# A change to a kernel

A Trainium2 kernel in Tile. Each change is traced through the code before it is run; then its result is given, and at the end why.

## The inputs

From the reference program:

~~~python
D_MODEL = 2048
BATCH = 1
SEQ = 256
DEPTH = 1
N_FOX_HEADS = 8
FOX_HEAD_DIM = D_MODEL // 16
FOX_WIDTH = N_FOX_HEADS * FOX_HEAD_DIM
N_MLSTM_HEADS = 4
MLSTM_V_DIM = D_MODEL // 8
MLSTM_QK_DIM = MLSTM_V_DIM // 2
MLSTM_WIDTH = N_MLSTM_HEADS * MLSTM_V_DIM
MLSTM_QK_WIDTH = N_MLSTM_HEADS * MLSTM_QK_DIM
MIX_WIDTH = FOX_WIDTH + MLSTM_WIDTH
CONV_WIDTH = 4
D_FF = ((8 * D_MODEL // 3 + 255) // 256) * 256
Q_BLOCK = 128
MLSTM_CHUNK = 64
N_ADA = 9
ALPHA = (2 * DEPTH) ** 0.25
BETA = (8 * DEPTH) ** -0.25
LN_EPS = 1e-5
COL_FOX_Q = 0
COL_FOX_K = COL_FOX_Q + FOX_WIDTH
COL_FOX_V = COL_FOX_K + FOX_WIDTH
COL_FOX_F = COL_FOX_V + FOX_WIDTH
COL_MLSTM_Q = COL_FOX_F + N_FOX_HEADS
COL_MLSTM_K = COL_MLSTM_Q + MLSTM_QK_WIDTH
COL_MLSTM_V = COL_MLSTM_K + MLSTM_QK_WIDTH
COL_MLSTM_I = COL_MLSTM_V + MLSTM_WIDTH
COL_MLSTM_F = COL_MLSTM_I + N_MLSTM_HEADS
COL_MLSTM_O = COL_MLSTM_F + N_MLSTM_HEADS
IN_WIDTH = COL_MLSTM_O + MLSTM_WIDTH
_drawn_inputs = setup_inputs
def setup_inputs(seed: int = 0) -> dict:
    key = jax.random.key(seed)
    ks = jax.random.split(key, 24)
    f32 = jnp.float32
    def nrm(k, shape, s):
        return jax.random.normal(k, shape, f32) * s
    D = D_MODEL
    return {
        'x': nrm(ks[0], (BATCH, SEQ, D), 1.0),
        'c': nrm(ks[1], (BATCH, D), 1.0),
        'w_ada': nrm(ks[2], (DEPTH, D, N_ADA * D), 0.1 * D ** -0.5),
        'b_ada': nrm(ks[3], (DEPTH, N_ADA * D), 0.01),
        'ffn1_w_in': nrm(ks[4], (DEPTH, D, 2 * D_FF), D ** -0.5),
        'ffn1_w_out': nrm(ks[5], (DEPTH, D_FF, D), BETA * D_FF ** -0.5),
        'ln1_g': 1.0 + nrm(ks[6], (DEPTH, D), 0.05),
        'ln1_b': nrm(ks[7], (DEPTH, D), 0.02),
        'w_in': nrm(ks[8], (DEPTH, D, IN_WIDTH), D ** -0.5),
        'fox_f_bias': jnp.linspace(1.0, 6.0, N_FOX_HEADS, dtype=f32)[None, :] + nrm(ks[9], (DEPTH, N_FOX_HEADS), 0.1),
        'mlstm_conv_w': nrm(ks[10], (DEPTH, CONV_WIDTH, 2 * MLSTM_QK_WIDTH), CONV_WIDTH ** -0.5),
        'mlstm_conv_b': nrm(ks[11], (DEPTH, 2 * MLSTM_QK_WIDTH), 0.02),
        'mlstm_i_bias': nrm(ks[12], (DEPTH, N_MLSTM_HEADS), 0.1),
        'mlstm_f_bias': jnp.linspace(3.0, 6.0, N_MLSTM_HEADS, dtype=f32)[None, :] + nrm(ks[13], (DEPTH, N_MLSTM_HEADS), 0.1),
        'mlstm_norm_g': 1.0 + nrm(ks[14], (DEPTH, MLSTM_WIDTH), 0.05),
        'w_out': nrm(ks[15], (DEPTH, MIX_WIDTH, D), BETA * MIX_WIDTH ** -0.5),
        'ln2_g': 1.0 + nrm(ks[16], (DEPTH, D), 0.05),
        'ln2_b': nrm(ks[17], (DEPTH, D), 0.02),
        'ffn2_w_in': nrm(ks[18], (DEPTH, D, 2 * D_FF), D ** -0.5),
        'ffn2_w_out': nrm(ks[19], (DEPTH, D_FF, D), BETA * D_FF ** -0.5),
        'ln3_g': 1.0 + nrm(ks[20], (DEPTH, D), 0.05),
        'ln3_b': nrm(ks[21], (DEPTH, D), 0.02),
    }
def setup_inputs(seed=0):
    import zlib
    import numpy as np
    out = dict(_drawn_inputs(seed))
    spreads = {}
    factors = {'b_ada': 5.098,
     'mlstm_conv_b': 7.331,
     'mlstm_i_bias': 200.0,
     'mlstm_norm_g': 6.076,
     'ln2_b': 2.802,
     'ln3_b': 2.772}
    for name, (base, spread) in spreads.items():
        noise = np.random.default_rng([zlib.crc32(name.encode()), seed]).standard_normal(out[name].shape)
        drawn = base * np.exp(spread * noise) if base else spread * noise
        out[name] = __import__('jax').numpy.asarray(drawn.astype(out[name].dtype))
    for name, factor in factors.items():
        out[name] = (out[name] * factor).astype(out[name].dtype)
    return out
~~~

## The kernel

This version passes the check below. Parts that the changes do not touch are left out, as marked.

~~~python
from contextlib import ExitStack, contextmanager
import concourse.bass as bass
import concourse.tile as tile
from concourse import mybir
from concourse._compat import with_exitstack
F32 = mybir.dt.float32
F32R = mybir.dt.float32r
AF = mybir.ActivationFunctionType
ALU = mybir.AluOpType
AX = mybir.AxisListType
PSUM = bass.MemoryType.PSUM
P = 128
T = 256
D = 2048
KD = D // P
DFF = 5632
KF = DFF // P
ALPHA = 2.0 ** 0.25
EPS = 1e-5
NFH = 8
NMH = 4
MV = 256
C_FQ, C_FK, C_FV = 0, 1024, 2048
C_MQ, C_MK, C_MV, C_MO = 3080, 3592, 4104, 5136
QK_SCALE = 128.0 ** -0.5
NEG = -1.0e30
# ... lines 27 to 34 left out
):
    nc = tc.nc
    V, S, G_, PE, SP = nc.vector, nc.scalar, nc.gpsimd, nc.tensor, nc.sync
    cst = ctx.enter_context(tc.tile_pool(name="cst", bufs=1))
    wp = ctx.enter_context(tc.tile_pool(name="wp", bufs=1))
    def gap(pool, nbytes, name):
        pool.tile([P, nbytes // 4], F32, tag=name, name=name)
    wp.tile([P, 4, 520], F32, tag="raw", bufs=3, name="raw_place")
    gap(wp, 320, "gap_hi")
    wp.tile([P, 1024], F32R, tag="hi", bufs=6, name="hi_place")
    wp.tile([P, 10], F32, tag="sums", bufs=4, name="sums_place")
    wp.tile([P, 2, 3], F32, tag="nm", bufs=4, name="nm_place")
    wp.tile([P, 1024], F32R, tag="lo", bufs=6, name="lo_place")
    ap = ctx.enter_context(tc.tile_pool(name="ap", bufs=1))
    sm = ctx.enter_context(tc.tile_pool(name="sm", bufs=2))
    pm = ctx.enter_context(tc.tile_pool(name="pm", bufs=5, space=PSUM))
    pa = ctx.enter_context(tc.tile_pool(name="pa", bufs=3, space=PSUM))
    def mm_tile(name):
        return pm.tile([P, 512], F32, tag="mm", name=name)
    def aux_tile(name):
        return pa.tile([P, 512], F32, tag="aux", name=name)
    ident = cst.tile([P, P], F32, name="ident")
# ... lines 57 to 59 left out
    tri = ap.tile([P, 2 * P], F32, tag="ahi", name="tri")
# ... lines 61 to 63 left out
    trir = cst.tile([P, 2 * P], F32R, name="trir")
# ... lines 65 to 67 left out
    crow = ap.tile([KD, P], F32, tag="alo", name="crow")
    SP.dma_start(crow, c[0].rearrange("(k p) -> k p", p=P))
    res = cst.tile([P, 2, D], F32, name="res")
    for a in range(2):
        SP.dma_start(res[:, a, :], x[0, a * P:(a + 1) * P, :])
    csil = cst.tile([P, KD], F32, name="csil")
# ... lines 74 to 76 left out
    bcol = cst.tile([P, 9, KD], F32, name="bcol")
    mhalf = cst.tile([P, 8], F32, name="mhalf")
    G_.memset(mhalf, -0.5)
    def load_bcol():
        brow = ap.tile([72, 2, P], F32, tag="ahi", name="brow")
        SP.dma_start(brow, b_ada[0].rearrange("(h r p) -> r h p", h=2, p=P))
        bps = aux_tile("bps")
        for i in range(2):
            PE.transpose(bps[:, i * 72:(i + 1) * 72], brow[:, i, :], ident[:72, :72])
        V.tensor_copy(bcol.rearrange("p v k -> p (v k)"), bps[:, :144])
        for v in (1, 4, 7):
            V.tensor_scalar_add(bcol[:, v, :], bcol[:, v, :], 1.0)
    gbias = cst.tile([P, 16], F32, name="gbias")
    hcol = cst.tile([P, 8, 6], F32, name="hcol")
    def load_mixer_smalls():
        hrow = ap.tile([6, 1024], F32, tag="acc", name="hrow")
# ... lines 93 to 106 left out
    def pinned():
        with ExitStack() as s:
            for i in pin.values():
                s.enter_context(tc.issue_after(i))
            yield
    def split(src, hi, lo):
        S.copy(hi, src)
        return V.tensor_tensor(out=lo, in0=src, in1=hi.bitcast(F32), op=ALU.subtract)
    scsh = cst.tile([P, 9, KD], F32, name="scsh")
    gate = cst.tile([P, D], F32, name="gate")
    def pair_cols(v, j):
        return w_ada[0, :, v * D:(v + 2) * D].rearrange("k (v n) -> k v n", v=2)[:, :, j * 512:(j + 1) * 512]
    def ada_acc(acc, raw, k):
        if k == 0:
            V.tensor_scalar_mul(acc, raw, csil[:, k:k + 1])
        else:
            V.scalar_tensor_tensor(out=acc, in0=raw, scalar=csil[:, k:k + 1], in1=acc,
                                   op0=ALU.mult, op1=ALU.add)
    def ada_split(acc, tag):
        ahi = ap.tile([P, 512], F32R, tag="ahi", name=f"ahi{tag}")
        alo = ap.tile([P, 512], F32R, tag="alo", name=f"alo{tag}")
        split(acc, ahi, alo)
        return ahi, alo
    def ada_sum(parts, tag):
        bc = aux_tile(f"bc{tag}")
        for i in range(2):
            PE.matmul(bc, onesr, parts[i], start=i == 0, stop=i == 1)
        return bc
    def ada_pair(v, js):
        for j in js:
            src = pair_cols(v, j)
            acc = ap.tile([P, 2, 512], F32, tag="acc", name=f"acc{v}_{j}")
            for k in range(KD):
                raw = ap.tile([P, 2, 512], F32, tag="araw", bufs=2, name=f"ar{v}_{j}_{k}")
# ... lines 141 to 143 left out
            for i in range(2):
# ... lines 145 to 148 left out
                dg = ap.tile([P, 4, P], F32, tag="alo", name=f"dg{v}_{j}_{i}")
# ... lines 150 to 154 left out
    def ada_gate(v, s):
        for j in range(2):
            c0 = v * D + j * 1024
            acc = ap.tile([P, 1024], F32, tag="acc", name=f"acc{v}_{j}")
            for k in range(KD):
                raw = ap.tile([P, 1024], F32, tag="araw", bufs=2, name=f"ar{v}_{j}_{k}")
# ... lines 161 to 175 left out
    PAUSE = 1
    def ada_queue(*parts):
        def gen():
            for p in parts:
                yield from p
                parts_done[0] += 1
                yield PAUSE
        ada_left["g"] = gen()
    parts_done = [0]
    owed = [0]
    def pump(n):
        owed[0] += n
        while owed[0] >= 1:
            with pinned():
                got = next(ada_left["g"], 0)
            if got is PAUSE:
                break
            owed[0] -= 1
    def need(n):
        while parts_done[0] < n and next(ada_left["g"], 0) != 0:
            owed[0] = 0
    def rsqrt(dst, vv):
        n = vv.shape[-1]
        gap(sm, n * 4, f"rq{n}")
        G_.tensor_tensor(out=dst, in0=vv, in1=mhalf[:, :n], op=ALU.pow)
    def together(*gens):
        gens = list(gens)
        while gens:
            gens = [g for g in gens if next(g, 0) is None]
    def row_std(mv, rs, st):
        V.bn_aggr(mv, st)
        yield
        V.tensor_scalar_add(mv[:, 1:2], mv[:, 1:2], EPS)
        yield
        rsqrt(rs, mv[:, 1:2])
        yield
    def small(n, tag, name):
        return (wp if tag == "sums" else sm).tile([P, n], F32, tag=tag, bufs=4, name=name)
    def stat_tile(tag):
        return sm.tile([P, 4, 6], F32, tag="st", bufs=6, name=f"st_{tag}")
    seq = [0]
    def ntag():
        seq[0] += 1
        return str(seq[0])
    def modulate_both(v, j, rs, xT):
        xf = npool.tile([P, 4, T], F32, tag="xf", name=f"xf{ntag()}")
# ... lines 222 to 242 left out
    def modulate_tile(v, a, k0, nk, rs, xT, xs=None, on_v=False):
        ts_ = slice(a * P, (a + 1) * P)
        n = npool.tile([P, nk * P], F32, tag="n", bufs=2, name=f"n_{ntag()}")
# ... lines 246 to 255 left out
        xf = npool.tile([P, nk, P], F32, tag="xf" if xs is None else "xe", bufs=2 if xs is None else 6,
# ... lines 257 to 268 left out
        hi, lo = (x[:, k0:k0 + nk, ts_] for x in xT)
        S.copy(hi, xf)
        yield
        yield V.tensor_tensor(out=lo, in0=xf, in1=hi.bitcast(F32), op=ALU.subtract)
    def new_xT(tag):
        return (xp.tile([P, KD, T], F32R, name=f"xhi_{tag}"), xp.tile([P, KD, T], F32R, name=f"xlo_{tag}"))
    def load_w(src, nk, w, name, by_parts=False, behind=None, into=None):
        raw = wp.tile([P, nk, w], F32, tag="raw", bufs=3, name=f"raw_{name}")
# ... lines 277 to 280 left out
        for q in range(nk // h):
# ... lines 282 to 293 left out
            hi = wp.tile([P, h, w], F32R, tag="hi", bufs=6, name=f"hi_{name}{q}")
            lo = wp.tile([P, h, w], F32R, tag="lo", bufs=6, name=f"lo_{name}{q}")
# ... lines 296 to 301 left out
    def mm3(o, ah, al, bh, bl, start, stop):
        PE.matmul(o, ah, bh, start=start, stop=False)
        PE.matmul(o, ah, bl, start=False, stop=False)
        PE.matmul(o, al, bh, start=False, stop=stop)
    def cols_form_a(src, c0, outs, xT, name, npump, halves=(0, 1)):
        xhi, xlo = xT
        for kh in halves:
            for k8, hi, lo in load_w(src[kh * 1024:(kh + 1) * 1024, c0:c0 + 256], 8, 256, f"{name}_{kh}"):
                k = kh * 8 + k8
                for f in range(2):
                    fs = slice(f * P, (f + 1) * P)
                    mm3(outs[f], hi[:, fs], lo[:, fs], xhi[:, k, :], xlo[:, k, :],
                        k == 8 * halves[0], k == 8 * halves[-1] + 7)
            npump()
    def ffn_in(w, xT, hT, j0, tag, npump):
        for j in range(j0, DFF // 256):
            ps = [mm_tile(f"gu_{tag}{j}_{f}") for f in range(2)]
            for gu in range(2):
                last = gu and j == DFF // 256 - 1
                cols_form_a(w, gu * DFF + j * 256, [p[:, gu * T:(gu + 1) * T] for p in ps], xT,
                            f"{tag}i{j}_{gu}", (lambda: None) if last else npump)
            for f in range(2):
                sg = sm.tile([P, T], F32, tag="sg", bufs=2, name=f"sg_{tag}{j}_{f}")
                S.activation(sg, ps[f][:, :T], AF.Silu)
                pin["h"] = V.tensor_tensor(out=hT[:, 2 * j + f, :], in0=sg, in1=ps[f][:, T:], op=ALU.mult).ins
        for _ in range(2):
            npump()
    def out_proj(w, rows, nk, tag, npump, finish, before=None, turned=False, spare=None):
        st = [stat_tile(f"{tag}{a}") for a in range(2)]
        nheld = 4 if spare else 3
        col = 0
        late = []
        def catch_up(n):
            while n and late:
                if next(late[0], 0) == 0:
                    late.pop(0)
                else:
                    n -= 1
        for width in (1024, 512, 512):
            nb, kn = width // 512, 2048 // width
            nu = nk // kn
            us = list(range(nu))
            if turned:
                us = us[nu // 2:] + us[nu // 4:nu // 2] + us[:nu // 4]
            ps = {(a, b): mm_tile(f"o_{tag}{col}{a}{b}") for b in range(nb) for a in range(2)}
            lastg = col + width == D
            held = []
            def products(a, args):
                ts_ = slice(a * P, (a + 1) * P)
                for k, hh, hl, hi, lo in args:
                    for b in range(nb):
                        mm3(ps[a, b], hh[:, ts_], hl[:, ts_], hi[:, b * 512:(b + 1) * 512],
                            lo[:, b * 512:(b + 1) * 512], k == us[0] * kn, k == us[-1] * kn + kn - 1)
            def add_up(a, ps=ps, col=col, bs=range(nb)):
                for b in bs:
                    cs = slice(col + b * 512, col + (b + 1) * 512)
                    r = res[:, a, cs]
                    V.tensor_tensor(out=ps[a, b], in0=ps[a, b], in1=gate[:, cs], op=ALU.mult)
                    yield
                    V.scalar_tensor_tensor(out=r, in0=r, scalar=ALPHA, in1=ps[a, b],
                                           op0=ALU.mult, op1=ALU.add)
                    yield
                    V.bn_stats(st[a][:, col // 512 + b, :], r)
                    yield
# ... lines 366 to 389 left out
            if lastg:
                catch_up(99)
                finish(lambda a: products(a, held), add_up, st)
            else:
                col += width
    def ln_params(g, b, tag):
        lg = lnp.tile([P, D], F32, tag="lg", name=f"lg_{tag}")
        lb = lnp.tile([P, D], F32, tag="lb", name=f"lb_{tag}")
        SP.dma_start(lg, g.to_broadcast([P, D]))
        SP.dma_start(lb, b.to_broadcast([P, D]))
        return lg, lb
# ... lines 401 to 440 left out
    def boundary(add_up, st, lgb, v, tag, xT, entry, nk, raws):
# ... lines 442 to 446 left out
        def w_hi():
            k = len(ws)
            hi = wp.tile([P, 1024], F32R, tag="hi", bufs=6, name=f"hi_{tag}e{k}")
            S.copy(hi, raws[k // 2][:, k % 2, :])
            ws.append((k, hi, wp.tile([P, 1024], F32R, tag="lo", bufs=6, name=f"lo_{tag}e{k}")))
        def w_lo(k):
            V.tensor_tensor(out=ws[k][2], in0=raws[k // 2][:, k % 2, :], in1=ws[k][1].bitcast(F32), op=ALU.subtract)
# ... lines 454 to 526 left out
            def first(a, j):
                r = res[:, a, j * 1024:(j + 1) * 1024]
                V.scalar_tensor_tensor(out=r, in0=r, scalar=mv[a][:, 0:1], in1=lgb[0][:, j * 1024:(j + 1) * 1024],
                                       op0=ALU.subtract, op1=ALU.mult)
            def second(a, c0, c1):
                r = res[:, a, c0:c1]
                V.scalar_tensor_tensor(out=r, in0=r, scalar=rs[a], in1=lgb[1][:, c0:c1], op0=ALU.mult, op1=ALU.add)
                SP.dma_start(out[0, a * P:(a + 1) * P, c0:c1], r)
# ... lines 535 to 547 left out
        def split_products(a, k, hi, lo, start, stop):
            ts_ = slice(a * P, (a + 1) * P)
            for b in range(2):
                bs = slice(b * 512, (b + 1) * 512)
                mm3(ps[a, b], xT[0][:, k, ts_], xT[1][:, k, ts_], hi[:, bs], lo[:, bs], start, stop)
# ... lines 553 to 566 left out
    def entry_of(load, got, u0, u1):
        for u in range(u0, u1):
            got[u] = []
            for item in load(u):
                got[u].append(item)
                yield
    R_F, R_IN, R_OUT, R_MX, R_A, R_B = 1.25, 1.2, 1, 1.42, 1.05, .6
    NP = 2
    right = dict(side="right")
    def at(rate):
        return lambda: pump(rate)
    NE = 24
    class Rows:
        def __init__(self, early, late):
            self.parts = early, late
        def __getitem__(self, key):
            p, f, t = key
            a, b = (f.start, f.stop) if isinstance(f, slice) else (f, f + 1)
            assert b <= NE or a >= NE
            r = self.parts[a >= NE][p, a % NE if a < NE else a - NE:b if b <= NE else b - NE, t]
            return r if isinstance(f, slice) else r[:, 0, :]
    hp = tc.alloc_tile_pool(name="hp1", bufs=1)
    h_late = hp.tile([P, KF - NE, T], F32, name="hT1b")
    h0 = [hp.tile([P, 2, T], F32R, name=f"h0_{i}") for i in range(2)]
    hp_early = tc.alloc_tile_pool(name="hp1e", bufs=1)
    hT = Rows(hp_early.tile([P, NE, T], F32, name="hT1a"), h_late)
    ep = tc.alloc_tile_pool(name="ep1", bufs=1)
    xp = tc.alloc_tile_pool(name="xp1", bufs=1, **right)
    npool = tc.alloc_tile_pool(name="np1", bufs=1, **right)
    xT = new_xT("f1")
    W1 = ffn1_w_in[0]
    def first_columns(j, acc, mb, ws, shifts=None):
        cps = aux_tile(f"cp{j}"), mm_tile(f"cq{j}")
        def column(q):
            cp = cps[q % 2][:, q:q + 2]
            qs = slice(q * P, (q + 1) * P)
            for v in range(2):
                if shifts is None:
                    PE.matmul(cp[:, v:v + 1], acc[:, v, qs], ones[:, 0:1], start=True, stop=True)
                elif v:
                    PE.matmul(cp[:, 1:2], acc[:, qs], ones[:, 0:1], start=True, stop=True)
                else:
                    PE.matmul(cp[:, 0:1], shifts[:, qs], ones[0:1, 0:1], start=True, stop=True)
            k = 4 * j + q
            V.tensor_tensor(out=scsh[:, 0:2, k:k + 1], in0=cp.unsqueeze(2), in1=bcol[:, 0:2, k:k + 1], op=ALU.add)
# ... lines 612 to 623 left out
    def first_ada0(ws):
        src = pair_cols(0, 0)
        acc = gate[:, :512]
        part = mm_tile("row0")
        shifts = ap.tile([P, 2, 512], F32, tag="acc", name="shifts")[0:1, 0, :]
        spots = [hT[:, 4 * i:4 * i + 4, :].rearrange("p f t -> p (f t)") for i in range(KF // 4)] + [gate[:, 1024:]]
        spots = [r.rearrange("p (v n) -> p v n", v=2) for r in spots]
        for k in range(KD):
            if k in (12, 13):
                raw = ap.tile([P, 2, 512], F32, tag="araw", bufs=2, name=f"ar0_0_{k}")
            elif k == 14:
                next(ws)
                raw = ep.tile([P, 2, 512], F32, tag="aw", name=f"ar0_0_{k}")
# ... lines 637 to 654 left out
    def first_ada(j):
        src = pair_cols(0, j)
        if j % 2:
            acc = ap.tile([P, 2, 512], F32, tag="acc", name=f"acc0_{j}")
        else:
            acc = gate[:, :1024].rearrange("p (v n) -> p v n", v=2)
        for k in range(KD):
            where, tag, n = (ep, "aw", 1) if k % 3 == 2 else (ap, "araw", 2)
            raw = where.tile([P, 2, 512], F32, tag=tag, bufs=n, name=f"ar0_{j}_{k}")
# ... lines 664 to 677 left out
    NS = 12
    def first_part(f0, f1):
        if f0 < KF:
            return hT[:, f0:f1, :]
        return gate[:, 1024 + (f0 - KF) * T:1024 + (f1 - KF) * T].rearrange("p (f t) -> p f t", t=T)
    def first_w(j, i):
        c0 = (i % 2) * DFF + i // 2 * 512
        for k, hi, lo in load_w(W1[j * 512:(j + 1) * 512, c0:c0 + 512], 4, 512, f"s{j}_{i}",
                                not i + j):
            yield 4 * j + k, hi, lo
    def first_in(j, i, ws):
# ... lines 689 to 697 left out
        for b, ps in enumerate(pss):
# ... lines 699 to 704 left out
            if j == 3 and gu:
                for f in range(f0, f0 + 2):
                    sg = sm.tile([P, T], F32, tag="sg", bufs=2, name=f"sgs{f}")
# ... lines 708 to 710 left out
    def ws_halves():
        it = first_w(0, 0)
        for _ in range(2):
            ws.extend(next(it) for _ in range(2))
            yield
# ... lines 716 to 739 left out
                    s.enter_context(tc.issue_after(x_cast[0]))
                    s.enter_context(tc.issue_after(pin["x"]))
                first_in(j, i, ws if i + j == 0 else first_w(j, i))
            for _ in range((2, 1, 2, 1, 2, 2, 1, 2, 1, 2, 1, 0)[i] if j < 3 else i not in (4, 9, 11)):
                with pinned():
                    next(fa, 0)
            if j == 3 and i > 2:
                pump(R_F)
    npool.release()
    ep.release()
    ffn_in(W1, xT, hT, NS, "f1", at(R_IN))
    xp.release()
    lnp = tc.alloc_tile_pool(name="ln1", bufs=1, **right)
    lgb = ln_params(ln1_g, ln1_b, "1")
    for t in ("hhi", "hlo"):
        lnp.tile([P, 2, T], F32R, tag=t, bufs=6, name=f"{t}_place")
    gap(lnp, 320, "gap_h")
    need(1)
    W = w_in[0]
    def mo_raw(u):
        raw = wp.tile([P, 2, 1024], F32, tag="raw", bufs=3, name=f"raw_mo{u}")
        SP.dma_start(raw, W[u * 256:(u + 1) * 256, C_MO:C_MO + 1024].rearrange("(k p) n -> p k n", p=P))
        return raw
    def mo_load(u):
        for k, hi, lo in load_w(W[u * 256:(u + 1) * 256, C_MO:C_MO + 1024], 2, 1024, f"mo_{u}", u == 3):
            yield 2 * u + k, hi, lo
    ent = {}
    def finish1(products, add_up, st):
        need(2)
        products(0)
        products(1)
        ent["dead"].release()
        hp.release()
        ent["xp"] = tc.alloc_tile_pool(name="xp2", bufs=1)
        gap(ent["xp"], 544, "gap_x")
        ent["np"] = tc.alloc_tile_pool(name="np2", bufs=1)
        ent["f"] = (add_up, st)
    def h_rows(k):
        if first:
            hhi, hlo = first.pop()
        else:
            hhi = lnp.tile([P, 2, T], F32R, tag="hhi", bufs=6, name=f"hh{ntag()}")
            hlo = lnp.tile([P, 2, T], F32R, tag="hlo", bufs=6, name=f"hl{ntag()}")
        split(hT[:, k:k + 2, :], hhi, hlo)
        return [(hhi[:, q, :], hlo[:, q, :]) for q in range(2)]
    first = [h0]
    def dead_rows():
        hp_early.release()
        ent["dead"] = dp = tc.alloc_tile_pool(name="dead", bufs=1)
        his, los = ([dp.tile([P, 2, 512], F32R, name=f"d{x}{q}") for q in range(2)] for x in ("hi", "lo"))
        for i in range(2):
            first.append([dp.tile([P, 2, T], F32R, name=f"d{x}{i}") for x in ("hh", "hl")])
        return [(his[q], [los[q]]) for q in range(2)]
    out_proj(ffn1_w_out[0], h_rows, KF, "f1", at(R_OUT), finish1, spare=dead_rows)
    xp, npool = ent["xp"], ent["np"]
    xT = new_xT("mx")
    raws = [mo_raw(u) for u in range(3)]
    mow = {}
    fence, _, xs, ws = boundary(*ent["f"], lgb, 3, "1", xT, entry_of(mo_load, mow, 3, 6), KD, raws)
    lnp.release()
    def sigmoid_table():
        q = sm.tile([P, 1], F32, tag="rq1", name="rq_table")
        tc.keep_in_program_order(S.activation(q, mhalf[:, :1], AF.Sigmoid))
    mps = {(a, b): mm_tile(f"mo{a}{b}") for a in range(2) for b in range(2)}
    with tc.issue_after(fence.ins):
        cols_1024(raws, xs, ws, mow, mo_load, mps, xT, at(R_MX), 0, 8, sigmoid_table)
    npool.release()
    xhi, xlo = xT
    mx = tc.alloc_tile_pool(name="mx", bufs=1, **right)
    yF = mx.tile([P, NFH, T], F32, tag="yF", name="yF")
    def m_tile(name, dt=F32):
        return mx.tile([P, 2, MV + 2], dt, tag="m", bufs=9, name=name)
    yM = [m_tile(f"yM{h}") for h in range(NMH)]
    og = [m_tile(f"og{h}") for h in range(NMH)]
    mask2 = mx.tile([P, 2 * P], F32, name="mask2")
    G_.memset(mask2, 0.0)
    G_.affine_select(out=mask2[:, P:], in_=mask2[:, P:], compare_op=ALU.is_ge, fill=NEG, base=0,
                     pattern=[[-1, P]], channel_multiplier=1)
    side = []
    done = set()
    def advance(n):
        for g in list(side):
            if n == 0:
                break
            got = next(g, 0)
            if got == 0:
                side.remove(g)
            n -= got is not True
    def until(names):
        while not done.issuperset(names):
            advance(NP)
    def step():
        pump(R_MX)
        advance(NP)
    def wait(names):
        while not done.issuperset(names):
            yield True
    emptied = [None]
    def cols_form_b(c0, col, ws, use, name):
        ps = {(a, b): mm_tile(f"b_{name}{col}{a}{b}") for b in range(len(ws)) for a in range(2)}
        cb = [sum(ws[:b]) for b in range(len(ws) + 1)]
        for u in range(4):
            for k4, hi, lo in load_w(W[u * 512:(u + 1) * 512, c0 + col:c0 + col + cb[-1]], 4, cb[-1],
                                     f"{name}{col}_{u}", behind=emptied[0] if u else None):
                k = u * 4 + k4
                for a in range(2):
                    ts_ = slice(a * P, (a + 1) * P)
                    for b in range(len(ws)):
                        bs = slice(cb[b], cb[b + 1])
                        mm3(ps[a, b][:, :ws[b]], xhi[:, k, ts_], xlo[:, k, ts_], hi[:, bs], lo[:, bs],
                            k == 0, k == KD - 1)
            step()
        for b in range(len(ws)):
            for a in range(2):
                emptied[0] = use(col + cb[b], a, ps[a, b], ws[b]).ins
    def log_sigmoid(dst, src):
        ab = sm.tile([P, 2, 12], F32, tag="ab", bufs=1, name="ab")
        V.scalar_tensor_tensor(out=ab, in0=src, scalar=-1.0, in1=src, op0=ALU.mult, op1=ALU.max)
        S.activation(ab, ab, AF.Exp, scale=-1.0)
        S.activation(ab, ab, AF.Ln, bias=1.0)
        V.tensor_scalar_min(dst, src, 0.0)
        V.tensor_tensor(out=dst, in0=dst, in1=ab, op=ALU.subtract)
    def cumsum_col(dst, lf, n, tag):
        ps = aux_tile(f"cc_{tag}")
        PE.matmul(ps[:, 0:n], triu1[:, :P], lf[:, 0, :], start=True, stop=True)
        PE.matmul(ps[:, n:2 * n], ones, lf[:, 0, :], start=True, stop=False)
        PE.matmul(ps[:, n:2 * n], triu1[:, :P], lf[:, 1, :], start=False, stop=True)
        V.tensor_copy(dst, ps[:, :2 * n].rearrange("p (a n) -> p a n", a=2))
    def form_a_four(c0, name, before_last=lambda: None):
        ps = [mm_tile(f"pr_{name}{i}") for i in range(2)]
        for u in range(4):
            if u == 3:
                before_last()
            for k4, hi, lo in load_w(W[u * 512:(u + 1) * 512, c0:c0 + 512], 4, 512, f"{name}{u}"):
                k = 4 * u + k4
                for f in range(4):
                    fs = slice(f * P, (f + 1) * P)
                    mm3(ps[f // 2][:, f % 2 * T:(f % 2 + 1) * T], hi[:, fs], lo[:, fs], xhi[:, k, :], xlo[:, k, :],
                        k + f % 2 == 0, k + f % 2 == KD)
            step()
        return [ps[f // 2][:, f % 2 * T:(f % 2 + 1) * T] for f in range(4)]
    gz = mx.tile([P, 2, 16], F32, name="gz")
    def use_fv(col, a, ps, w):
        wv = min(w, 1024 - col)
        out_ = S.copy(yF[:, col // P:(col + wv) // P, a * P:(a + 1) * P],
                      ps[:, :wv].rearrange("p (h n) -> p h n", n=P))
        if wv < w:
            out_ = S.copy(gz[:, a, 0:8], ps[:, wv:w])
            V.tensor_tensor(out=gz[:, a, 0:8], in0=gz[:, a, 0:8], in1=gbias[:, 0:8], op=ALU.add)
        return out_
    lg = mx.tile([P, 2, 12], F32, name="lg")
    ccol = mx.tile([P, 2, 12], F32, name="ccol")
    fcol, mcol = ccol[:, :, 0:8], ccol[:, :, 8:12]
    LO = 32
    nfrow = mx.tile([P, T], F32R, name="nfrow")
    ng = mx.tile([P, T], F32R, name="ng")
    lg2 = mx.tile([P, 2, LO + 8], F32, name="lg2")
    acol = mx.tile([P, 2, LO + 4], F32, name="acol")
    for t in (nfrow.bitcast(F32), ng.bitcast(F32), lg2, acol):
        G_.memset(t, 0.0)
    rowsel = mx.tile([P, 8], F32R, name="rowsel")
    V.tensor_tensor(out=rowsel, in0=ident[:, :8], in1=ident[:, LO:LO + 8], op=ALU.add)
    def sel(h):
        return rowsel[:, h:h + 1].to_broadcast([P, P])
    def fox_head(qs, h):
        yield from wait(["gates"])
        lps = aux_tile(f"lps{h}")
        s = mx.tile([P, 3 * P], F32, tag="s", bufs=2, name=f"s{h}")
        nm = wp.tile([P, 2, 3], F32, tag="nm", bufs=4, name=f"nm{h}")
        for qt in range(2):
            cs = slice(qt * P, P + qt * T)
            nk = P * (qt + 1)
            PE.matmul(lps[:, cs], qs[:, 0, qt * P:(qt + 1) * P], qs[:, 1, :nk], start=True, stop=False)
            PE.matmul(lps[:, cs], sel(h), nfrow[:, :nk], start=False, stop=True)
        cols = [slice(0, P), slice(P, 3 * P)]
        with tc.manual_schedule(engines={mybir.EngineType.DVE}):
            for qt, cs in enumerate(cols):
                V.scalar_tensor_tensor(out=s[:, cs], in0=lps[:, cs], scalar=fcol[:, qt, h:h + 1],
                                       in1=mask2[:, T - P * (qt + 1):], op0=ALU.add, op1=ALU.add)
            for qt, cs in enumerate(cols):
                V.tensor_reduce(out=nm[:, qt, 0:1], in_=s[:, cs], axis=AX.X, op=ALU.max, negate=True)
        for qt, cs in enumerate(cols):
            S.activation(s[:, cs], s[:, cs], AF.Exp, bias=nm[:, qt, 0:1], accum_out=nm[:, qt, 1:2])
        for qt, cs in enumerate(cols):
            V.reciprocal(nm[:, qt, 2:3], nm[:, qt, 1:2])
            S.mul(s[:, cs], s[:, cs], nm[:, qt, 2:3])
        done.add(f"qs{h}")
        yield
        tps = aux_tile(f"ptp{h}")
        for i in range(3):
            PE.transpose(tps[:, i * P:(i + 1) * P], s[:, i * P:(i + 1) * P], ident)
        if h in (2, 3):
            pT = mx.tile([P, 2, T + 4], F32, tag="u", bufs=2, name=f"pT{h}").rearrange("p a t -> p (a t)")
        else:
            pT = mx.tile([P, 3 * P], F32, tag="pT", bufs=2, name=f"pT{h}")
        S.copy(pT[:, :3 * P], tps[:, :3 * P])
        yield
        if h < 4:
            yield from wait(["fv0"])
        yps = aux_tile(f"yps{h}")
        PE.matmul(yps[:, :T], yF[:, h, :P], pT[:, :T], start=True, stop=False)
        PE.matmul(yps[:, P:T], yF[:, h, P:], pT[:, T:3 * P], start=False, stop=True)
        S.copy(yF[:, h, :], yps[:, :T])
        done.add(f"row{h}")
        yield
    for h in range(NMH):
        V.memset(yM[h][:, :, MV:], 1.0)
    def use_mv(col, a, ps, w):
        wv = min(w, 1024 - col)
        for i in range(0, wv, MV):
            out_ = S.copy(yM[(col + i) // MV][:, a, :MV], ps[:, i:i + MV])
        if wv < w:
            S.copy(gz[:, a, 12:16], ps[:, wv:wv + 4])
            out_ = S.copy(gz[:, a, 8:12], ps[:, wv + 4:w])
            V.tensor_tensor(out=gz[:, a, 8:12], in0=gz[:, a, 8:12], in1=gbias[:, 12:16], op=ALU.add)
            V.tensor_tensor(out=gz[:, a, 12:16], in0=gz[:, a, 12:16], in1=gbias[:, 8:12], op=ALU.add)
        return out_
    nacol = mx.tile([P, 2, 4], F32, name="nacol")
    em = mx.tile([P, 2, 4], F32, name="em")
    gp = [mx.tile([LO + 4, P + T], F32, name=f"gp{i}") for i in range(2)]
    def gates():
        log_sigmoid(lg, gz[:, :, 0:12])
        yield
        cumsum_col(ccol, lg, 12, "g")
        for i in (0, LO):
            V.tensor_copy(lg2[:, :, i:i + 8], lg[:, :, 0:8])
        ps = aux_tile("frow")
        PE.matmul(ps[:LO + 8, :T], lg2[:, 0, :], triu1, start=True, stop=False)
        PE.matmul(ps[:LO + 8, P:T], lg2[:, 1, :], triu1[:, :P], start=False, stop=True)
        S.mul(nfrow[:LO + 8], ps[:LO + 8, :T], -1.0)
        low = nfrow[LO:LO + 8]
        V.scalar_tensor_tensor(out=low, in0=ps[LO:LO + 8, :T], scalar=-1.0, in1=low.bitcast(F32),
                               op0=ALU.mult, op1=ALU.subtract)
        for i in (0, LO):
            V.tensor_tensor(out=acol[:, :, i:i + 4], in0=gz[:, :, 12:16], in1=mcol, op=ALU.subtract)
        V.tensor_scalar_mul(nacol, acol[:, :, 0:4], -1.0)
        yield
        aps = aux_tile("aps")
        for a in range(2):
            PE.transpose(aps[:LO + 4, a * P:(a + 1) * P], acol[:, a, :], ident)
        for i in range(2):
            V.memset(gp[i][:, :P], 0.0)
        V.tensor_scalar_max(gp[0][:, P:], aps[:LO + 4, :T], 0.0)
        for i in range(8):
            sh = 1 << i
            V.tensor_tensor(out=gp[(i + 1) % 2][:, P:], in0=gp[i % 2][:, P:],
                            in1=gp[i % 2][:, P - sh:P + T - sh], op=ALU.max)
        S.copy(ng[:LO + 4], gp[0][:, P:])
        low = ng[LO:LO + 4]
        V.tensor_tensor(out=low, in0=gp[0][LO:, P:], in1=low.bitcast(F32), op=ALU.subtract)
        for _ in range(4):
            yield
        gps = aux_tile("gps")
        for a in range(2):
            PE.transpose(gps[:, a * 4:(a + 1) * 4], gp[0][:4, P + a * P:P + (a + 1) * P], ident[:4, :4])
        V.tensor_tensor(out=em, in0=mcol, in1=gps[:, :8].rearrange("p (a n) -> p a n", a=2), op=ALU.add)
        S.activation(em, em, AF.Exp, scale=-1.0)
        done.add("gates")
        yield
    def conv_part(us, os_, i):
        for h, o in enumerate(os_):
            hc = hcol[:, 4 * i + h, :]
            u, y = us[h // 2][:, h % 2, :], o[:, i, :]
            S.activation(y, u[:, 4:4 + T], AF.Identity, bias=hc[:, 4:5], scale=hc[:, 3:4])
            for jj in range(3):
                V.scalar_tensor_tensor(out=y, in0=u[:, 1 + jj:1 + jj + T], scalar=hc[:, jj:jj + 1], in1=y,
                                       op0=ALU.mult, op1=ALU.add)
            if h % 2:
                yield
        for o in os_:
            S.activation(o[:, i, :], o[:, i, :], AF.Silu)
            if i:
                S.mul(o[:, 1, :], o[:, 1, :], QK_SCALE)
        if i:
            q = sm.tile([P, 1], F32, tag="rq1", name="rq_exp")
            S.activation(q, os_[3][:, 1, 0:1], AF.Exp, scale=0.0)
        done.add(f"conv{i}")
        yield
    ss = mx.tile([P, 2, NMH], F32, name="ss")
    def hm(h):
        return yM[h][:, :, :MV]
    def mlstm_head(o, h):
        yield from wait(["gates", "conv1"])
        qm, km = o[:, 0, :], o[:, 1, :]
        gb = aux_tile(f"gb{h}")
        sps = [aux_tile(f"sps{h}")[:, :T], gb[:, T:T + P]]
        dm = mx.tile([P, T + P], F32, tag="dm", bufs=2, name=f"dm{h}")
        PE.matmul(gb[:, :T], sel(h), ng, start=True, stop=True)
        for i in range(2):
            PE.matmul(sps[i], km[:, i * P:(i + 1) * P], qm[:, i * P:], start=True, stop=True)
        for i in range(2):
            d = dm[:, i * T:T + i * P]
            S.activation(d, gb[:, i * P:T], AF.Relu, bias=nacol[:, i, h:h + 1])
            S.activation(d, d, AF.Exp, scale=-1.0)
            V.tensor_tensor(out=d[:, :P], in0=d[:, :P], in1=triu1[:, :P], op=ALU.mult)
            V.tensor_tensor(out=d, in0=sps[i], in1=d, op=ALU.mult)
        done.add(f"o{h}")
        yield
        yield True
        nps = [aux_tile(f"nps{h}{tt}") for tt in range(2)]
        for tt in range(2):
            PE.matmul(nps[tt][:, :MV + 1], dm[:, tt * P:(tt + 1) * P], yM[h][:, 0, :MV + 1],
                      start=True, stop=tt == 0)
        PE.matmul(nps[1][:, :MV + 1], dm[:, T:], yM[h][:, 1, :MV + 1], start=False, stop=True)
        for tt in range(2):
            dn = sm.tile([P, 2], F32, tag="dn", bufs=4, name=f"dn{h}{tt}")
            V.scalar_tensor_tensor(out=dn[:, 0:1], in0=nps[tt][:, MV:MV + 1], scalar=-1.0, in1=em[:, tt, h:h + 1],
                                   op0=ALU.mult, op1=ALU.max)
            V.tensor_tensor(out=dn[:, 0:1], in0=nps[tt][:, MV:MV + 1], in1=dn[:, 0:1], op=ALU.max)
            V.reciprocal(dn[:, 1:2], dn[:, 0:1])
            S.mul(hm(h)[:, tt, :], nps[tt][:, :MV], dn[:, 1:2])
            S.activation(nps[tt][:, :MV], hm(h)[:, tt, :], AF.Square, accum_out=ss[:, tt, h:h + 1])
        done.add(f"head{h}")
        yield
    rr = mx.tile([P, 8], F32, name="rr")
    def mlstm_rms():
        yield from wait([f"head{h}" for h in range(NMH)])
        V.tensor_scalar(out=ss, in0=ss, scalar1=1.0 / MV, scalar2=EPS, op0=ALU.mult, op1=ALU.add)
        rsqrt(rr, ss.rearrange("p a n -> p (a n)"))
        done.add("rms")
        yield
    m_parts = {}
    def mlstm_out(h):
        yield from wait(["rms"])
        for tt in range(2):
            o = og[h][:, tt, :MV]
            V.scalar_tensor_tensor(out=o, in0=hm(h)[:, tt, :], scalar=rr[:, tt * 4 + h:tt * 4 + h + 1],
                                   in1=o, op0=ALU.mult, op1=ALU.mult)
        yield
        yp = aux_tile(f"ytp{h}")
        for tt in range(2):
            for b in range(2):
                PE.transpose(yp[:, b * T + tt * P:b * T + (tt + 1) * P],
                             og[h][:, tt, b * P:(b + 1) * P], ident)
        his, los = (m_tile(f"y{i}_{h}", F32R) for i in "hl")
        for b in range(2):
            hi, lo = m_parts[h, b] = his[:, b, :MV], los[:, b, :MV]
            y, g = yp[:, b * T:(b + 1) * T], hcol[:, 2 * h + b, 5:6]
            S.activation(hi, y, AF.Copy, scale=g)
            V.scalar_tensor_tensor(out=lo, in0=y, scalar=g, in1=hi.bitcast(F32), op0=ALU.mult, op1=ALU.subtract)
            done.add(f"row{8 + 2 * h + b}")
        yield
    for a in range(2):
        for h in range(NMH):
            emptied[0] = S.activation(og[h][:, a, :MV], mps[a, h // 2][:, h % 2 * MV:(h % 2 + 1) * MV],
                                      AF.Sigmoid).ins
    cols_form_b(C_FV, 512, [256, 264], use_fv, "fv")
    cols_form_b(C_MV, 512, [256, 264], use_mv, "mv")
    side.append(gates())
    cols_form_b(C_MV, 0, [512], use_mv, "mv")
    def new_qk(name, before):
        until(before)
        return mx.tile([P, 2, T], F32, tag="qk", bufs=4, name=name)
    def fox_heads(h0, name, before):
        qs = {}
        def queries():
            for h in range(h0, h0 + 4):
                qs[h] = new_qk(f"qs{h}", before(h))
                S.mul(qs[h][:, 0, :], psq[h - h0], QK_SCALE)
        psq = form_a_four(C_FQ + h0 * P, f"f{name}")
        psk = form_a_four(C_FK + h0 * P, f"f{name}k", queries)
        for h in range(h0, h0 + 4):
            S.copy(qs[h][:, 1, :], psk[h - h0])
            side.append(fox_head(qs[h], h))
    fox_heads(4, "b", lambda h: ())
    for i, c0 in enumerate((C_MQ, C_MK)):
        ps = form_a_four(c0, f"m{i}")
        if i:
            until(["conv0"])
        us = [mx.tile([P, 2, T + 4], F32, tag="u", bufs=2, name=f"u_{i}_{h}") for h in range(2)]
        for u in us:
            V.memset(u[:, :, 0:4], 0.0)
        for h in range(NMH):
            S.copy(us[h // 2][:, h % 2, 4:], ps[h])
        if i == 0:
            os_ = [new_qk(f"o_{h}", [f"qs{h + 4}"]) for h in range(NMH)]
        side.append(conv_part(us, os_, i))
    side += [mlstm_head(o, h) for h, o in enumerate(os_)]
    side.append(mlstm_rms())
    side += [mlstm_out(h) for h in range(NMH)]
    fox_heads(0, "a", lambda h: [f"o{h}"])
    cols_form_b(C_FV, 0, [512], use_fv, "fv")
    done.add("fv0")
    xp.release()
    lnp = tc.alloc_tile_pool(name="ln2", bufs=1)
    lgb = ln_params(ln2_g, ln2_b, "2")
    def before(k):
        until([f"row{i}" for i in (k, k + 1)])
        if k == 2:
            need(4)
    gap(lnp, 224, "gap_y")
    yhi, ylo = (lnp.tile([P, NFH, T], F32R, name=f"y{i}") for i in ("hi", "lo"))
    def y_rows(k):
        if k >= 8:
            return [m_parts[(k - 8) // 2, b] for b in range(2)]
        hi, lo = yhi[:, k:k + 2, :], ylo[:, k:k + 2, :]
        if f"parts{k}" not in done:
            split(yF[:, k:k + 2, :], hi, lo)
            done.add(f"parts{k}")
        return [(hi[:, q, :], lo[:, q, :]) for q in range(2)]
    W2 = ffn2_w_in[0]
    def gu_raw(u):
        raw = wp.tile([P, 2, 2, 512], F32, tag="raw", bufs=3, name=f"raw_gu{u}")
        src = W2[u * 256:(u + 1) * 256, :].rearrange("k (g n) -> k g n", g=2)[:, :, :512]
        for k in range(2):
            SP.dma_start(raw[:, k], src[k * P:(k + 1) * P])
        return raw.rearrange("p k g n -> p k (g n)")
    def gu_load(u):
        raw = gu_raw(u)
        for k in range(2):
            hi = wp.tile([P, 1024], F32R, tag="hi", bufs=6, name=f"hi_gu{u}{k}")
            lo = wp.tile([P, 1024], F32R, tag="lo", bufs=6, name=f"lo_gu{u}{k}")
            for b in range(2):
                bs = slice(b * 512, (b + 1) * 512)
                split(raw[:, k, bs], hi[:, bs], lo[:, bs])
            yield 2 * u + k, hi, lo
    def finish2(products, add_up, st):
        products(0)
        products(1)
        mx.release()
        ent["xp"] = tc.alloc_tile_pool(name="xp3", bufs=1, **right)
        ent["np"] = tc.alloc_tile_pool(name="np3", bufs=1, **right)
        ent["f"] = (add_up, st)
    def dead_heads():
        hi = mx.tile([P, 2, 2, 512], F32R, tag="yF", name="yw")
        lo = [mx.tile([P, 1, 512], F32R, tag="qk", bufs=4, name=f"yw{k}") for k in range(4)]
        return [(hi[:, q], lo[2 * q:2 * q + 2]) for q in range(2)]
    out_proj(w_out[0], y_rows, KD, "mx", step, finish2, before, True, dead_heads)
    xp, npool = ent["xp"], ent["np"]
    xT = new_xT("f2")
    raws = [gu_raw(u) for u in range(3)]
    guw = {}
    fence, mr2, xs, ws = boundary(*ent["f"], lgb, 6, "2", xT, entry_of(gu_load, guw, 3, 4), 8, raws)
    lnp.release()
    gups = {(a, g): mm_tile(f"ge{g}{a}") for a in range(2) for g in range(2)}
    with tc.issue_after(fence.ins):
        cols_1024(raws, xs, ws, guw, gu_load, gups, xT, at(R_A), 0, 4)
    npool.release()
    hp = tc.alloc_tile_pool(name="hp2", bufs=1)
    hT = hp.tile([P, KF, T], F32, name="hT2")
    first.append([hp.tile([P, 2, T], F32R, name=f"h1_{i}") for i in range(2)])
    npool = tc.alloc_tile_pool(name="np4", bufs=1, **right)
    def part(a, g):
        i = 36 + 4 * a + 2 * g
        return hT[:, i:i + 2, :].rearrange("p f t -> p (f t)")
    for a in range(2):
        for g in range(2):
            S.copy(part(a, g), gups[a, g])
    def half_in(j, kh, tag):
        ps = [mm_tile(f"{tag}{j}_{f}") for f in range(2)]
        for gu in range(2):
            cols_form_a(W2, gu * DFF + j * 256, [p[:, gu * T:(gu + 1) * T] for p in ps], xT,
                        f"{tag}{j}_{gu}", at(R_B if kh else R_A), (kh,))
        return ps
    def late_features(i, n):
        need(n)
        mb = modulate_both(6, i, mr2, xT)
        next(mb)
        return mb
    for j in range(2, 10):
        if j == 8:
            for _ in mb:
                pass
        if j == 7:
            mb = late_features(2, 5)
        ps = half_in(j, 0, "fh")
        for f in range(2):
            i = 2 * j + f
            S.copy(hT[:, i, :], ps[f][:, :T])
            S.copy(hT[:, i + 16, :], ps[f][:, T:])
    mb = late_features(3, 6)
    gups = {(a, g): mm_tile(f"gf{g}{a}") for a in range(2) for g in range(2)}
    cols_1024([], {}, [], {}, gu_load, gups, xT, at(R_B), 4, 8, lambda: [None for _ in mb])
    for a in range(2):
        for g in range(2):
            V.tensor_tensor(out=part(a, g), in0=part(a, g), in1=gups[a, g], op=ALU.add)
        S.activation(part(a, 0), part(a, 0), AF.Silu)
        V.tensor_tensor(out=part(a, 0), in0=part(a, 0), in1=part(a, 1), op=ALU.mult)
    for j in range(2, 10):
        ps = half_in(j, 1, "fs")
        if j == 2:
            for a in range(2):
                tp = aux_tile(f"tpe{a}")
                for q in range(4):
                    PE.transpose(tp[:, q * P:(q + 1) * P], part(a, 0)[:, q * P:(q + 1) * P], ident)
                S.copy(hT[:, 0:4, a * P:(a + 1) * P], tp.rearrange("p (k t) -> p k t", k=4))
        for f in range(2):
            i = 2 * j + f
            g, u = hT[:, i, :], hT[:, i + 16, :]
            V.tensor_tensor(out=g, in0=g, in1=ps[f][:, :T], op=ALU.add)
            V.tensor_tensor(out=u, in0=u, in1=ps[f][:, T:], op=ALU.add)
            sg = sm.tile([P, T], F32, tag="sg", bufs=2, name=f"sgf{i}")
            S.activation(sg, g, AF.Silu)
            V.tensor_tensor(out=g, in0=sg, in1=u, op=ALU.mult)
    npool.release()
    ffn_in(W2, xT, hT, 10, "f2", at(R_B))
    need(7)
    xp.release()
    lnp = tc.alloc_tile_pool(name="ln3", bufs=1, **right)
    lgb = ln_params(ln3_g, ln3_b, "3")
    for t in ("hhi", "hlo"):
        lnp.tile([P, 2, T], F32R, tag=t, bufs=6, name=f"{t}_place")
    gap(lnp, 320, "gap_h")
    def finish3(products, add_up, st):
        to_out(products, add_up, st, lgb)
    out_proj(ffn2_w_out[0], h_rows, KF, "f2", at(R_B), finish3)
    hp.release()
    lnp.release()
_INS = ['x', 'c', 'w_ada', 'b_ada', 'ffn1_w_in', 'ffn1_w_out', 'ln1_g', 'ln1_b', 'w_in', 'fox_f_bias',
        'mlstm_conv_w', 'mlstm_conv_b', 'mlstm_i_bias', 'mlstm_f_bias', 'mlstm_norm_g', 'w_out',
        'ln2_g', 'ln2_b', 'ffn2_w_in', 'ffn2_w_out', 'ln3_g', 'ln3_b']
_OUTS = [((1, 256, 2048), 'float32')]
def kernel(**inputs):
    import numpy as _np
    import concourse.bacc as _bacc
    import concourse.tile as _tile
    from concourse import mybir as _mybir
    from concourse.bass_utils import run_bass_kernel_spmd as _run
    nc = _bacc.Bacc("TRN2", target_bir_lowering=False, num_devices=1)
    arrays, args = {}, []
    for name in _INS:
        a = _np.ascontiguousarray(inputs[name])
        arrays[f"in_{name}_dram"] = a
        args.append(nc.dram_tensor(f"in_{name}_dram", a.shape, _mybir.dt.from_np(a.dtype), kind="ExternalInput").ap())
    for i, (shape, dtype) in enumerate(_OUTS):
        dt = _mybir.dt.from_np(_np.dtype(dtype))
        args.append(nc.dram_tensor(f"out_{i}_dram", shape, dt, kind="ExternalOutput").ap())
    with _tile.TileContext(nc) as tc:
        layer_kernel(tc, *args)
    r = _run(nc, [arrays], core_ids=[0])
    return r.results[0]["out_0_dram"]
~~~

## The check

Each version is built for the chip and then run in the instruction-level simulator with its race detector on. The run must end, and the outputs must be finite and agree with the reference within bounds. A version can fail by a data race, a semaphore race, a deadlock, NaN or inf, wrong values, a read of memory that it has not written, or a refusal by the build. The simulator fills memory that was never written with NaN and refuses most reads of bytes that still belong to an earlier tile. Tile gives a tile its slot at its first write; tiles of one tag take their slots in the order in which the code first writes them, while other ready work may be reordered; a deadlock over slots is found when the kernel is built.

## Change 1, to the kernel above

~~~diff
--- before.py
+++ after.py
@@ -901,10 +901,13 @@
     V.tensor_tensor(out=rowsel, in0=ident[:, :8], in1=ident[:, LO:LO + 8], op=ALU.add)
     def sel(h):
         return rowsel[:, h:h + 1].to_broadcast([P, P])
+    def earlier(h, n):
+        n = (h - 4) % 8 - n
+        return [(n + 4) % 8] if n >= 0 else []
     def fox_head(qs, h):
-        yield from wait(["gates"])
+        yield from wait(["gates"] + [f"turned{e}" for e in earlier(h, 3)])
         lps = aux_tile(f"lps{h}")
-        s = mx.tile([P, 3 * P], F32, tag="s", bufs=2, name=f"s{h}")
+        s = mx.tile([P, 3 * P], F32, tag="s", bufs=3, name=f"s{h}")
         nm = wp.tile([P, 2, 3], F32, tag="nm", bufs=4, name=f"nm{h}")
         for qt in range(2):
             cs = slice(qt * P, P + qt * T)
@@ -925,6 +928,7 @@
             S.mul(s[:, cs], s[:, cs], nm[:, qt, 2:3])
         done.add(f"qs{h}")
         yield
+        yield from wait([f"row{e}" for e in earlier(h, 2)])
         tps = aux_tile(f"ptp{h}")
         for i in range(3):
             PE.transpose(tps[:, i * P:(i + 1) * P], s[:, i * P:(i + 1) * P], ident)
@@ -933,6 +937,7 @@
         else:
             pT = mx.tile([P, 3 * P], F32, tag="pT", bufs=2, name=f"pT{h}")
         S.copy(pT[:, :3 * P], tps[:, :3 * P])
+        done.add(f"turned{h}")
         yield
         if h < 4:
             yield from wait(["fv0"])
@@ -1019,7 +1024,7 @@
     def hm(h):
         return yM[h][:, :, :MV]
     def mlstm_head(o, h):
-        yield from wait(["gates", "conv1"])
+        yield from wait(["gates", "conv1"] + [f"head{h - 2}"] * (h > 1))
         qm, km = o[:, 0, :], o[:, 1, :]
         gb = aux_tile(f"gb{h}")
         sps = [aux_tile(f"sps{h}")[:, :T], gb[:, T:T + P]]
@@ -1101,7 +1106,6 @@
         for h in range(h0, h0 + 4):
             S.copy(qs[h][:, 1, :], psk[h - h0])
             side.append(fox_head(qs[h], h))
-    fox_heads(4, "b", lambda h: ())
     for i, c0 in enumerate((C_MQ, C_MK)):
         ps = form_a_four(c0, f"m{i}")
         if i:
@@ -1112,12 +1116,14 @@
         for h in range(NMH):
             S.copy(us[h // 2][:, h % 2, 4:], ps[h])
         if i == 0:
-            os_ = [new_qk(f"o_{h}", [f"qs{h + 4}"]) for h in range(NMH)]
+            os_ = [new_qk(f"o_{h}", ()) for h in range(NMH)]
         side.append(conv_part(us, os_, i))
     side += [mlstm_head(o, h) for h, o in enumerate(os_)]
     side.append(mlstm_rms())
     side += [mlstm_out(h) for h in range(NMH)]
-    fox_heads(0, "a", lambda h: [f"o{h}"])
+    NP = 3
+    fox_heads(4, "b", lambda h: [f"o{h - 4}"])
+    fox_heads(0, "a", lambda h: [f"qs{h + 4}"])
     cols_form_b(C_FV, 0, [512], use_fv, "fv")
     done.add("fv0")
     xp.release()
~~~

### Trace

1. Hunks in order.
 - `earlier(h, n)` is new; the first wait of `fox_head` gains `turned` names; tag "s" of pool `mx` goes from 2 to 3 slots of [P, 384] F32 (1536 B).
 - `fox_head` gains a wait on `row` names before `tps`, where tag "pT" (2 slots) or "u" is taken.
 - `done.add(f"turned{h}")` follows the copy out of `tps`.
 - `mlstm_head` also waits on `head{h-2}`; tag "dm", 2 slots.
 - `fox_heads(4, ...)` leaves its place ahead of the mLSTM projections.
 - `os_` no longer waits on `qs4..7`; tag "qk", 4 slots.
 - `NP = 3`, and `fox_heads(4)` then `fox_heads(0)` follow with new conditions.

2. Names. `NP = 2` and `NP = 3` sit in the same function body. `until` and `step` read `NP` as a closure cell, so calls after the line see 3 and earlier calls see 2. `[f"head{h - 2}"] * (h > 1)` gives an empty list for h = 0 and 1. `wait([])` and `until(())` return at once, since any set is a superset of an empty one.

3. `earlier` by hand. The index (h-4)%8 maps 4,5,6,7,0,1,2,3 to 0..7. With n = 3, heads 4,5,6 give [], 7 gives [4], 0 gives [5], 1 gives [6], 2 gives [7], 3 gives [0]. With n = 2, heads 4,5 give [], 6 gives [4], 7 gives [5], 0 gives [6], 1 gives [7], 2 gives [0], 3 gives [1]. This matches the order in which the heads are appended to `side`.

4. Tag "s". Can a fourth `s` be written in code before the first one's readers are traced? `s7` is first written after `turned4`. That name is set after `PE.transpose(tps..., s[...])`, the last read of `s4`. The middle trip is `s1` after `turned6`, the last `s3` after `turned0`. Every slot's reader precedes its next writer in the code, so Tile's release can be met. Can one head overtake another in first-write order? Head i+1 could come before head i only if its waits cleared sooner; even then three live tiles at most exist, because each head waits for the one three back. Closed.

5. Tags "pT" and "u". Pool slots of "pT" go to heads 4,5,6,7,0,1 and hold until `PE.matmul(yps..., pT...)`, which precedes `row{h}`. Head 6 waits `row4`, head 7 `row5`, head 0 `row6`, head 1 `row7`: two live at most. Heads 2 and 3 take "u" after `u_1_0` and `u_1_1`, whose readers are in `conv_part(us, os_, 1)`. Any fox head is now built only after `o0..o3`, which need `conv1`, so those reads are traced.

6. Tag "qk". First writes: `o_0..o_3` in conv 0 (four slots, all fresh), then `qs4..qs7`, then `qs0..qs3`, then the `yw` tiles. `queries` calls `until(["o0"])` ... `until(["o3"])` before each `S.mul(qs[h][:, 0, :], ...)`. The last reads of `qm` and `km` are the `sps` matmuls before `done.add(f"o{h}")`; the `rq_exp` read of `os_[3]` is in conv 1, earlier still. `qs0..3` wait `qs4..7`, set after the `lps` matmuls that read `qs`. Is there a `qs` read after `done.add(f"qs{h}")`? `fox_head` names `qs` only in the `lps` loop, so no.

7. Do the `until` loops end? `o0` and `o1` need `gates` and `conv1`; `gates()` and both conv generators are in `side` already. `o2` needs `head0`, `o3` needs `head1`, neither of which waits on a fox head. `advance` counts only yields that are not True, so blocked generators do not eat the 3. `qs7` needs `turned4`, which for head 4 needs nothing beyond `gates`. Before `done.add("fv0")`, heads 0 and 1 reach `turned` and stop at `wait(["fv0"])`; head 2 stops at `row0`, head 3 at `row1`. No `until` in that span asks for `row0`: `queries` of the last group asks `qs4..qs7` only. After `fv0`, `before(k)` asks for rows and they run in order 0,1,2,3. No cycle of names exists.

8. "dm". `mlstm_head` h = 2 takes its `dm` after `head0`, set after the `nps` matmuls that read `dm0`; h = 3 after `head1`. Two live at most. `yM`, `og` and the y parts keep their order under tag "m".

9. PSUM. "mm" has 5 banks: `psq` 2 plus `psk` 2 are held while `until` runs inside `queries`, and generators take only "aux" banks. The aux tiles `lps`, `tps`, `yps`, `gb`, `sps` and `nps` are each written and read in the code between two yields, so none of them has a reader still to be traced when its generator is suspended. The two accumulating matmuls into `gb` are separate start/stop groups and unchanged. Bank conflicts between two engines within one tile are ordered by Tile.

10. Data. Heads 4..7 read `yF[:, 4:8]`, written by the first `cols_form_b(C_FV, 512, ...)`, which still comes earlier. `nfrow`, `fcol` and `mask2` precede `gates` or are written at set-up. `yM` is complete before the mLSTM heads. Heads 0..3 still wait on `fv0`. `out_proj` with `turned=True` visits k = 8..15, then 4..7, then 0..3, each through `before`, so every row name is awaited; where `spare` is called is in left-out lines.

11. Space. `mx` grows by 1536 B and the kernel is tight, so bytes are added. At 32-byte granules: yF 8192, m 9×2080 = 18720, mask2 1024, gz 128, lg 96, ccol 96, nfrow and ng 2048, lg2 320, acol 288, rowsel 32, s now 4608, pT 3072, u 4160, qk 8192, nacol and em 64, gp 3072, ss and rr 64, dm 3072. The sum is 57248. With `xp2` at 32768 + 544 it is 90560 beside the fixed pools. After `xp.release()`, `ln2` holds 32992, which is less.

12. What does the passing code already fit? In the FFN-2 output phase, hT 45056, two h1 tiles 4096, and `lnp` 16384 + 24576 + 320 give 90432 beside the same fixed pools. The new peak exceeds that by 128 B. Fixed pools from printed lines: `cst` about 27616, `wp` 74816, `ap` 16384, `sm` about 3000 plus small unseen tags, near 122.1 KB. Against about 212,800 B usable (about 208 KiB, by the Trainium skill's SBUF page) some 90.7 KB remain, about 100 B over the need. Some small tiles are in left-out lines, so this is a narrow fit rather than a proof.

13. Weighing. The waits match slot counts exactly on "s", "pT", "dm" and "qk"; no name is awaited that cannot be set. The riskiest new access is the write of `qs4` over the slot of `o_0`, closed by `until(before)` on `o0`, set after the `sps` matmuls. The chief remaining doubt is the space in `mx`, second a slot deadlock. The forecast is that the version passes.

Verdict before the run: it passes the check (chance of passing: 83 in 100).

### Result

The version passed the check.

## Why change 1 passed

A near version deadlocked:

~~~text
DeadlockException: Deadlock detected!
Tile sps3_10459 (needed by I-10462, InstMatmult from kernel.py::1029) is waiting for a slot of tag 'aux' of pool 'pa' (bufs=3); all of that tag's slots are held by gb2_10444, gb3_10458, sps2_10445.
Tile dm2_10446 (needed by I-10450, InstActivation from kernel.py::1032) is waiting for a slot of tag 'dm' of pool 'mx' (bufs=2); all of that tag's slots are held by dm0_10332, dm1_10346.
Tile qs7_10737 (needed by I-10738, InstActivation from kernel.py::1098) is waiting for a slot of tag 'qk' of pool 'mx' (bufs=4); all of that tag's slots are held by o_3_9835, qs4_10731, qs5_10733, qs6_10735.
[cut]
~~~

From that version to this one:

~~~diff
--- before.py
+++ after.py
@@ -902,8 +902,11 @@
     def sel(h):
         return rowsel[:, h:h + 1].to_broadcast([P, P])
+    def earlier(h, n):
+        n = (h - 4) % 8 - n
+        return [(n + 4) % 8] if n >= 0 else []
     def fox_head(qs, h):
-        yield from wait(["gates"])
+        yield from wait(["gates"] + [f"turned{e}" for e in earlier(h, 3)])
         lps = aux_tile(f"lps{h}")
-        s = mx.tile([P, 3 * P], F32, tag="s", bufs=2, name=f"s{h}")
+        s = mx.tile([P, 3 * P], F32, tag="s", bufs=3, name=f"s{h}")
         nm = wp.tile([P, 2, 3], F32, tag="nm", bufs=4, name=f"nm{h}")
         for qt in range(2):
@@ -926,4 +929,5 @@
         done.add(f"qs{h}")
         yield
+        yield from wait([f"row{e}" for e in earlier(h, 2)])
         tps = aux_tile(f"ptp{h}")
         for i in range(3):
@@ -934,4 +938,5 @@
             pT = mx.tile([P, 3 * P], F32, tag="pT", bufs=2, name=f"pT{h}")
         S.copy(pT[:, :3 * P], tps[:, :3 * P])
+        done.add(f"turned{h}")
         yield
         if h < 4:
@@ -1020,5 +1025,5 @@
         return yM[h][:, :, :MV]
     def mlstm_head(o, h):
-        yield from wait(["gates", "conv1"])
+        yield from wait(["gates", "conv1"] + [f"head{h - 2}"] * (h > 1))
         qm, km = o[:, 0, :], o[:, 1, :]
         gb = aux_tile(f"gb{h}")
~~~

The tightest place is the pair of tags "dm" (2 slots) and "aux" (3 banks). `dm0` is freed only by the `nps` matmuls of head 0, and these need an "aux" bank themselves. Tiles of one tag get their slots in code order, by Tile's stated rule. So `dm2` is safe when it is traced after head 0's `nps` part.

The line that ensures it is `wait(["gates", "conv1"] + [f"head{h - 2}"] * (h > 1))`: `head0` is set after those matmuls.

The near version lacks it, and its message shows the cycle. `dm2` waits on `dm0` and `dm1`; `gb2`, `sps2` and `gb3` hold "aux"; `sps3` waits for a bank, with the first `nps` tile presumably queued behind it. `qs7` follows, since `o_3` is still to be read by the `sps3` matmul.

A likely trip under `NP = 3`: conv 1's last yield, head 0 and head 1 use one round. In the next, conv 1's end counts one, both heads `yield True` uncounted, and heads 2 and 3 start before any `nps`. Under `NP = 2` the same trip starts only head 1 in that second round and head 2 after head 0's `nps`, which likely protected the kernel before the change (not run with its other generators counted).

On a chip. No chip run of this version is shown, and a pass in the simulator leaves that open.

The trace in hindsight. The forecast was right. Step 8 decided it: `head0` precedes `dm2`, `head1` precedes `dm3`; it did not bring in the "aux" banks that close the near version's cycle.

Step 7 is false at "`advance` counts only yields that are not True": an exhausted generator returns 0, and `n -= got is not True` counts that too.

Step 9 is false at "two accumulating matmuls into `gb`": both have `start=True, stop=True`.

The byte sums of steps 11 and 12 recount to 57248, 90560 and 90432. The remaining room rested on a guess at `sm` and unseen tiles; the pass settles the fit and the slot order. Step 10 left the `spare` call to left-out lines.

To carry over. When a change raises how many generators advance per round, check for each tag that the tile whose release a new tile awaits has its last reader traced first, or that this reader waits on nothing behind the new tile, counting also the PSUM banks that reader must obtain.
